# A change to a kernel

A Trainium2 kernel in raw Bass. Each change is traced through the code before it is run; then its result is given, and at the end why.

## The inputs

From the reference program:

~~~python
D_MODEL = 1024
BATCH = 1
SEQ = 1024
DEPTH = 1
DEC_BATCH = 8
DEC_SEQ = 8
PAST_LEN = 8192
PAGE_SIZE = 128
N_MEM = 256
MEM_HEADS = 4
MEM_DH = D_MODEL // MEM_HEADS
RET_HEADS = 4
RET_W = D_MODEL // 2
RET_DV = RET_W // RET_HEADS
RET_DK = RET_DV // 2
RET_QK = RET_HEADS * RET_DK
RET_CHUNK = 128
ROPE_BASE = 10000.0
RWKV_N = 64
RWKV_W = D_MODEL - RET_W
RWKV_HEADS = RWKV_W // RWKV_N
LORA_W = 64
LORA_A = 64
LORA_G = 128
LNX_EPS = 64e-5
N_RET_COLS = 2 * RET_QK + 2 * RET_W
N_RWKV_COLS = 3 * RWKV_W + LORA_W + LORA_A + LORA_G
N_IN_COLS = N_RET_COLS + N_RWKV_COLS
N_GROUPS = 4
EXP_PER_GROUP = 8
N_EXPERTS = N_GROUPS * EXP_PER_GROUP
TOP_K = 2
D_EXPERT = D_MODEL // 2
MOE_BLOCK = 128
EPS = 1e-6
kernel_name = 'hymba_retnet_rwkv7_hmoe_step'
~~~

The reference program's inputs, by name, type and shape:

~~~text
x_prompt: float32 [1, 1024, 1024]
x_sample: float32 [8, 8, 1024]
mem_prompt: float32 [1, 256, 1024]
state_ret: float32 [1, 8, 4, 64, 128]
state_rwkv: float32 [1, 8, 8, 64, 64]
state_shift: float32 [1, 8, 1792]
cache_mem_k: float32 [1, 8, 256, 4, 256]
cache_mem_v: float32 [1, 8, 256, 4, 256]
g_mix: float32 [1, 1024]
w_in: float32 [1, 1024, 3328]
ret_gn: float32 [1, 512]
rwkv_mu: float32 [1, 1792]
rwkv_w0: float32 [1, 512]
rwkv_w2: float32 [1, 64, 512]
rwkv_a0: float32 [1, 512]
rwkv_a2: float32 [1, 64, 512]
rwkv_g2: float32 [1, 128, 512]
rwkv_k_k: float32 [1, 512]
rwkv_k_a: float32 [1, 512]
rwkv_r_k: float32 [1, 8, 64]
rwkv_lnx_w: float32 [1, 512]
rwkv_lnx_b: float32 [1, 512]
w_out: float32 [1, 1024, 1024]
g_mem_q: float32 [1, 1024]
g_mem_kv: float32 [1, 1024]
w_mq: float32 [1, 1024, 1024]
w_mk: float32 [1, 1024, 1024]
w_mv: float32 [1, 1024, 1024]
w_mo: float32 [1, 1024, 1024]
g_ffn: float32 [1, 1024]
w_group_router: float32 [1, 1024, 4]
b_group_router: float32 [1, 4]
w_expert_router: float32 [1, 1024, 32]
b_expert_router: float32 [1, 32]
w_e_gate: float32 [1, 32, 1024, 512]
w_e_up: float32 [1, 32, 1024, 512]
w_e_down: float32 [1, 32, 512, 1024]
g_final: float32 [1024]
~~~

## The kernel

This version passes the check below. Parts that the changes do not touch are left out, as marked.

~~~python
from contextlib import ExitStack
import numpy as np
import concourse.bass as bass
from concourse import mybir
ALU = mybir.AluOpType
ACT = mybir.ActivationFunctionType
AX = mybir.AxisListType
F32 = mybir.dt.float32
I32 = mybir.dt.int32
U32 = mybir.dt.uint32
P = 128
D = 1024
KC = D // P
SEQ = 1024
DB, DS = 8, 8
NS = DB * DS
NT = SEQ // P
TILES = NT + 1
ROWS = TILES * P
PAST = 8192
NMEM, MH, MDH = 256, 4, 256
# ... lines 22 to 29 left out
NG, EPG = 4, 8
# ... lines 31 to 97 left out
class Core:
# ... lines 99 to 104 left out
    def end_phase(self):
        self.nc.clear_and_free_semaphores(list(self.sems.values()))
# ... lines 107 to 116 left out
        self.ident, self.i64 = sb("ident", [P, P]), sb("i64", [P, WN])
        self.lev = sb("lev", [P, LEVELS, CH])
        self.mset = sb("mset", [P, 2, 4, P])
        self.after = sb("after", [P, P])
# ... lines 121 to 129 left out
def phase_project(core, PS, odd_hi, odd_lo, w, mx):
    nc, d, sem = core.nc, core.dram, core.sem
    S_ = lambda n: sem("pj_" + n)
# ... lines 133 to 151 left out
    with ExitStack() as ctx:
# ... lines 153 to 164 left out
        with nc.Block() as block:
            @block.sync
            def _(sp):
# ... lines 168 to 180 left out
                def put(c, t):
# ... lines 182 to 188 left out
                    if t == NT:
                        sp.dma_start(d["out_shift_s"][:, cols], raw[DS - 1:NS:DS, 0:n]).then_inc(S_("raw_stored"), 16)
                def bring(c, t):
# ... lines 192 to 198 left out
                    if t == NT:
# ... lines 200 to 202 left out
                        sp.dma_start(up[0:NS:DS, b, 0:n], d["mu_shift"][:, cols]).then_inc(to, 16)
                def store(c, t):
# ... lines 205 to 211 left out
                    sp.dma_start(d["proj"][t * P:t * P + rows_of(t), col:col + width], out[0:rows_of(t), n % BUFS, 0:width]).then_inc(S_(f"stored{n % BUFS}"), 16)
                def load_constants():
                    sp.wait_ge(S_("w_split"), KC * NCH)
                    sp.wait_ge(S_("projected"), TILES * (NCH - 1))
                    with nc.allow_non_contiguous_dma(reason="small rows, once"):
                        for dst, src in mx.constants(d):
                            sp.dma_start(dst, src).then_inc(S_("mixer_consts"), 16)
# ... lines 219 to 446 left out
def phase_mixers(core, PS, mx):
# ... lines 448 to 455 left out
    with ExitStack() as ctx:
        sb = lambda n, s, t=F32: ctx.enter_context(nc.sbuf_tensor("mx_" + n, s, t))
        pin, rope, vec, wa, g2, ident, i64 = mx.pin, mx.rope, mx.vec, mx.wa, mx.g2, mx.ident, mx.i64
        lev, mset, after, chunk, dbias, cdec, seq, kdec = mx.lev, mx.mset, mx.after, mx.chunk, mx.dbias, mx.cdec, mx.seq, mx.kdec
# ... lines 460 to 501 left out
        S_ = lambda n: sem("mx_" + n)
        x_before = lambda i, l, g: 2 * (LEVELS - 1) * i + 2 * (l - 1) + g
        t_before = lambda i, l, g: 2 * LEVELS * i + 2 * l + g
        with nc.Block() as block:
# ... lines 506 to 565 left out
            def _(v):
                lk = Steps(v, S_("dve_own"))
                def keys(j):
# ... lines 569 to 738 left out
                def spread(h):
                    v.tensor_tensor(bx[:, h], bk[:, hw[h]].unsqueeze(1).to_broadcast([P, DB, WN]), over(seq[:], WN), ALU.mult).then_inc(S_("spread_dve"), 1)
# ... lines 741 to 761 left out
            def _(po):
# ... lines 763 to 797 left out
                def spread_values():
                    po.wait_ge(S_("Us_turns"), HP)
                    for h in range(RH):
                        po.tensor_tensor(vx[:, h], pin[0:NS, 0, OV:OV + RW][:, hv[h]].unsqueeze(1).to_broadcast([NS, DB, RDV]),
# ... lines 802 to 822 left out
            def _(act):
# ... lines 824 to 847 left out
                def decays(j):
# ... lines 849 to 854 left out
                    nch = DB if k else 2
                    act.activation(ex[:, 2], PS[:, 4, :], ACT.Exp, bias=dbias[:, k, 2:3])
                    act.activation(ex[:, 1], PS[:, 7, :], ACT.Exp, bias=dbias[:, k, 1:2], scale=-1.0)
                    act.activation(ex[:, 0], PS[:, 7, :], ACT.Exp, bias=dbias[:, k, 0:1])
                    if k:
                        act.activation(ex[:, 3], PS[:, 6, :], ACT.Exp, bias=dbias[:, k, 4:5])
                    act.activation(pc[:, j % 2, :, 0:nch], PS[:, 5, 0:HP * nch].rearrange("p (m c) -> p m c", m=HP), ACT.Exp,
# ... lines 862 to 967 left out
            def _(pe):
                def mm(out, a, b, start=True, stop=True):
                    return pe.matmul(out, a, b, start=start, stop=stop, skip_group_check=True)
                def turn_qk(j):
                    pe.wait_ge(S_("qk_ready"), j + 1)
                    for n in range(4):
                        ins = pe.transpose(PS[:, 4, n * P:(n + 1) * P], qk[:, 2 * n:2 * n + 2, :].rearrange("p h n -> p (h n)"), ident[:])
                    ins.then_inc(S_("qkT"), 1)
                def turn_lora(j):
                    pe.wait_ge(S_("lora_act"), j + 1)
                    for n in range(2):
                        ins = pe.transpose(PS[:, 5, n * P:(n + 1) * P], lora[:, n * P:(n + 1) * P], ident[:])
# ... lines 980 to 996 left out
                def decays(j):
# ... lines 998 to 1006 left out
                    n = DB if k else 2
# ... lines 1008 to 1025 left out
                def turn(i):
# ... lines 1027 to 1029 left out
                    for n, t in enumerate((A_, B_, R_, K_)):
                        if n == 2 and i >= 1:
                            pe.wait_ge(S_("y_copied"), i)
                        for m in range(HP):
                            ins = pe.transpose(PS[:, n, m * P:(m + 1) * P], stage[:, i % 2, t, m * P:(m + 1) * P], ident[:])
                        ins.then_inc(S_("turned"), 1)
                def retention_sample():
                    r = slice(0, NS)
                    pe.wait_ge(S_("decays"), NT + 1)
                    pe.wait_ge(S_("Ss_loaded"), 32)
                    for m in range(RP):
                        for b in range(DB):
                            for q in range(PR):
                                ins = mm(PS[:, 6 + q, m * NS + b * DS:m * NS + (b + 1) * DS], Ss[rows[q], m, b, :], qkT[rows[q], m, b * DS:(b + 1) * DS])
                    ins.then_inc(S_("oT_done"), 1)
                def retention_sample_out():
                    r = slice(0, NS)
                    pe.wait_ge(S_("oT_ready"), 1)
                    for m in range(RP):
                        for q in range(PR):
                            h = 2 * m + q
                            mm(PS[r, 5, hv[h]], oT[:, (q * RP + m) * NS:(q * RP + m + 1) * NS], ident[:], stop=False)
# ... lines 1052 to 1192 left out
                for m in range(HP):
                    for b in range(DB):
                        ins = pe.transpose(PS[:, m, b * WN:(b + 1) * WN], Sv[:, b, 2 * m:2 * m + 2, :].rearrange("p h k -> p (h k)"), ident[0:WN, 0:WN])
# ... lines 1196 to 1201 left out
                r = slice(0, NS)
# ... lines 1203 to 1207 left out
                for m in range(HP):
                    for b in range(DB):
                        for q in range(PR):
                            ins = mm(PS[rows[q], 4, m * P:(m + 1) * P].rearrange("p (x t) -> p x t", x=2)[:, :, b * DS:(b + 1) * DS],
                                     Us[rows[q], m, b, :], TQ[rows[q], 0:2, m, b * DS:(b + 1) * DS])
# ... lines 1213 to 1217 left out
                for m in range(HP):
                    mm(PS[r, 5, m * P:(m + 1) * P], AU(m, 0), ident[:], start=m == 0, stop=False)
                for m in range(HP):
                    mm(PS[r, 4, m * P:(m + 1) * P], AU(m, 1), ident[:], start=m == 0, stop=False)
# ... lines 1222 to 1245 left out
                for m in range(HP):
# ... lines 1247 to 1250 left out
                    for b in range(DB):
# ... lines 1252 to 1256 left out
                for m in range(HP):
                    ins = pe.transpose(PS[0:WN, 4, m * P:(m + 1) * P], U[:, 2 * NT % 3, m, :], ident[:])
                ins.then_inc(S_("U_turns"), 1)
def phase_attention(core, PS, routed, raw):
    nc, d, sem = core.nc, core.dram, core.sem
    S_ = lambda n: sem("at_" + n)
# ... lines 1263 to 1265 left out
    MT = NMEM // P
# ... lines 1267 to 1271 left out
    with ExitStack() as ctx:
# ... lines 1273 to 1276 left out
        slots = sb("slots", [P, DB, MT, D])
        Vm = sb("v", [P, MT, D])
        with ExitStack() as first:
            kT = first.enter_context(nc.sbuf_tensor("at_kT", [P, KC, NMEM], F32))
# ... lines 1281 to 1287 left out
        M, before = sb("M", [P, TILES, NE]), sb("before", [P, TILES + 1, NE])
        s = sb("s", [P, 12, TILES])
        og, tg, sel = sb("og", [P, TILES, NG]), sb("tg", [P, TILES, NG]), sb("sel", [P, TILES, EPG, NG])
# ... lines 1291 to 1296 left out
        gkv, g, ident, expo = sb("gkv", [P, KC]), sb("g", [P, KC]), sb("ident", [P, P]), sb("expo", [P, 2])
        with ExitStack() as first:
            ring = first.enter_context(nc.sbuf_tensor("at_ring", [P, RING, PIECE, D], F32))
        qT, p = sb("qT", [P, KC, P]), sb("p", [P, MH, NMEM])
        bT, hn = sb("bT", [P, KC, P]), sb("hn", [P, D])
        o_hi, o_lo = sb("o_hi", [P, KC, P], F32R), sb("o_lo", [P, KC, P], F32R)
        mem = mk = h[:, 0:MT]
        qz = Vm[:].rearrange("p m (c t) -> p (m c) t", c=MH)
# ... lines 1305 to 1310 left out
        def own_head(hd, bank):
            return two(bank)[:, 2 * hd:2 * hd + 2, :].rearrange("p c (b x) -> p c b x", x=MH * DS)[:, :, :, hd * DS:(hd + 1) * DS]
        h_bank = lambda i: (4, 6, 0)[min(i, 2)]
        hnT = lambda i: qT if i < NT - 1 else bT
# ... lines 1315 to 1322 left out
        with nc.Block() as block:
            @block.sync
            def _(sp):
# ... lines 1326 to 1353 left out
                sp.dma_start(mem, d["mem_prompt"][0].rearrange("(p m) n -> p m n", m=MT)).then_inc(S_("mem_loaded"), 16)
                load_piece(WK, 0)
                sp.dma_start(ident[:], d["ident"]).then_inc(S_("small"), 16)
# ... lines 1357 to 1365 left out
                with nc.allow_non_contiguous_dma(reason="small"):
                    for dst, src in [(wr[:, :, 0:NG], d["w_group_router"][0].rearrange("(p c) n -> p c n", p=P)),
# ... lines 1368 to 1370 left out
                        sp.dma_start(dst, src).then_inc(S_("consts"), 16)
                for j in range(NPC):
                    load_piece(W_OUT, j)
                sp.wait_ge(S_("k_ready"), MT)
                sp.dma_start(d["out_mk"].rearrange("(p m) n -> p m n", m=MT), mk).then_inc(S_("mk_stored"), 16)
# ... lines 1376 to 1378 left out
                sp.wait_ge(S_("k_turned"), MT)
# ... lines 1380 to 1384 left out
                for t in range(TILES):
# ... lines 1386 to 1388 left out
                    if t == 0:
                        sp.wait_ge(S_("v_ready"), MT)
                        sp.dma_start(d["out_mv"].rearrange("(p m) n -> p m n", m=MT), Vm[:]).then_inc(S_("mv_stored"), 16)
                    if t + 3 < TILES:
                        load_mixed(t + 3)
                        load_x(t + 3)
                    if 1 <= t <= 3:
# ... lines 1396 to 1403 stand in the diff
                    if i == NT - 2:
                        sp.wait_ge(S_("queried"), TILES)
                        for dst, src in ((strict[:], d["upper"]), (cnt_c[:], d["count"]), (valid[:], d["valid"]), (token[:], d["token"])):
# ... lines 1407 to 1415 stand in the diff
                store_h2(NT)
                store_hn(NT)
                for b in range(HB):
                    sp.wait_ge(S_(f"h_stored{b}"), 16 * 2 * (TILES // HB))
                sp.wait_ge(S_("hn_stored"), 16 * TILES)
# ... lines 1421 to 1423 left out
            def _(po):
                po.memset(expo[:], -0.5).then_inc(S_("expo"), 1)
                po.wait_ge(S_("expo"), 1)
                po.wait_ge(S_("mem_ms"), 1)
                po.tensor_tensor(st[:, 8:10], st[:, 6:8], expo[:], ALU.pow).then_inc(S_("mem_rstd"), 1)
                def rstd_of(kind, par, count):
                    po.wait_ge(S_(kind + "_ms"), count)
                    po.tensor_tensor(rstd_c(par), ms_c(par), expo[:, 0:1], ALU.pow).then_inc(S_(kind + "_rstd"), 1)
                rstd_of("front", 0, 1)
                rstd_of("front", 0, 2)
                for i in range(NT):
                    if i + 2 < TILES:
                        rstd_of("front", 0, i + 3)
                    rstd_of("back", 1, i + 1)
                po.wait_ge(S_("valued"), NT)
                po.memset(Vm[:], 0.0).then_inc(S_("qz_zero"), 1)
                po.wait_ge(S_("qz_zero"), 1)
                po.wait_ge(S_("qT"), TILES)
                for hd in range(MH):
                    dst = qz[:, 2 * hd:2 * hd + 2, :].rearrange("p c (b x) -> p c b x", x=MH * DS)[:, :, :, hd * DS:(hd + 1) * DS]
                    po.tensor_copy(dst, qT[:, 2 * hd:2 * hd + 2, 0:NS].rearrange("p c (b t) -> p c b t", t=DS)).then_inc(S_("qz"), 1)
                rstd_of("back", 1, TILES)
            @block.vector
            def _(v):
                lk = Steps(v, S_("dve"))
                def low(a, j):
                    n = piece(a, j)
                    lo, hi = home[a % 2][1], home[a % 2][0]
                    v.wait_ge(S_("high"), n + 1)
                    ks = slice(PIECE * j, PIECE * (j + 1))
# ... lines 1454 to 1463 left out
                def mem_turned(m):
                    v.wait_ge(S_("mem_turned"), m + 1)
                    v.tensor_tensor(Vm[:, m].rearrange("p (c t) -> p c t", t=P), two(2 * m), gkv[:].unsqueeze(2).to_broadcast([P, KC, P]), ALU.mult).then_inc(S_("mem_gained"), 1)
                def mem_low(m):
                    v.wait_ge(S_("mem_high"), m + 1)
                    v.tensor_tensor(a_lo[:, m], Vm[:, m].rearrange("p (c t) -> p c t", t=P), as_f32(a_hi[:, m]), ALU.subtract).then_inc(S_("memT"), 1)
# ... lines 1470 to 1502 left out
                    v.wait_ge(S_("h_high"), i + 1)
                    n = P if i < NT else NS
                    to = a_lo[:, par] if i < NT else a_hi[:, par, :, NS:P]
                    v.tensor_tensor(to, two(h_bank(i))[:, :, 0:n], as_f32(a_hi[:, par, :, 0:n]), ALU.subtract).then_inc(S_("hT"), 1)
                def maxima(i, n, bank):
# ... lines 1508 to 1514 stand in the diff
                def divide(i, n):
                    v.wait_ge(S_("exps"), i + 1)
                    lk(v.reciprocal(st[:, 24:24 + n], st[:, 20:20 + n]))
                    v.tensor_tensor(p[:, 0:n, :], p[:, 0:n, :], st[:, 24:24 + n].unsqueeze(2).to_broadcast([P, n, NMEM]), ALU.mult).then_inc(S_("p_ready"), 1)
                def o_low(i):
                    v.wait_ge(S_("o_high"), i + 1)
                    v.tensor_tensor(o_lo[:], two(6), as_f32(o_hi[:]), ALU.subtract).then_inc(S_("oT"), 1)
                def hn_turned(i):
# ... lines 1523 to 1525 left out
                    else:
                        v.wait_ge(S_("valued"), NT)
                    v.tensor_copy(hnT(i)[:], two(hn_bank(i))).then_inc(S_("hnT"), 1)
                def logits(i):
                    v.wait_ge(S_("routed"), i + 1)
                    v.tensor_tensor(L[:, i], PS[:, lg_bank(i), 0:NR], br[:], ALU.add).then_inc(S_("lg_ready"), 1)
# ... lines 1532 to 1548 left out
                def pick(dst, src, best, t, n):
# ... lines 1550 to 1553 left out
                    lk(tt(dst, t, bc(s[:, 11, 0:NT].unsqueeze(2), NT, n), ALU.is_equal))
                def prompt_choices():
                    pr = slice(0, NT)
                    v.wait_ge(S_("tables"), 16 * 4)
                    v.wait_ge(S_("lg_ready"), NT)
                    v.memset(ones[:], 1.0)
                    gl = L[:, pr, 0:NG]
                    pick(og[:, pr], gl, s[:, 0, pr], tg[:, pr], NG)
                    tt(tg[:, pr], gl, bc(s[:, 0, pr].unsqueeze(2), NT, NG), ALU.subtract).then_inc(S_("g_shift"), 1)
# ... lines 1563 to 1567 left out
                    tt(s[:, 3, pr], s[:, 2, pr], s[:, 1, pr], ALU.subtract).then_inc(S_("e_shift"), 1)
# ... lines 1569 to 1578 left out
                def prompt_places():
                    pr = slice(0, NT)
                    v.wait_ge(S_("ranks"), 1)
                    b = PS[:, RANKS, 0:NT * NE].rearrange("p (t e) -> p t e", e=NE)
                    for k in range(2):
                        ins = tt(tmp[:, k, pr], b, flat(O[:, k, pr]), ALU.mult)
                    lk(ins)
                    lk(red(rank[:, :, pr], tmp[:, :, pr], AX.X, ALU.add))
                    for k in range(2):
                        ps = slice(k * TILES, k * TILES + NT)
                        tt(at_slot[:, ps], bc(rank[:, k, pr].unsqueeze(2), NT, CAP), bc(slot_no.unsqueeze(1), NT, CAP), ALU.is_equal).then_inc(S_("placed"), 1)
                        tt(of_block[:, ps], flat(O[:, k, pr]), bc(token[:, pr].unsqueeze(2), NT, NE), ALU.mult).then_inc(S_("placed"), 1)
                    for k in range(2):
                        ins = tt(tmp[:, k, pr], flat(O[:, k, pr]), bc(eid.unsqueeze(1), NT, NE), ALU.mult)
                    lk(ins)
                    red(expert[:, :, pr], tmp[:, :, pr], AX.X, ALU.add)
                    v.wait_ge(S_("exps_p"), 1)
                    weights(pr, tg[:, pr])
# ... lines 1597 to 1602 left out
                def pick_one(dst, src, best, t, n, scale=None):
# ... lines 1604 to 1607 left out
                    if scale is None:
                        return v.tensor_scalar(dst, t, top, None, ALU.is_equal)
                    return v.tensor_scalar(dst, t, top, scale, ALU.is_equal, ALU.mult)
                def sample_places():
                    at = lambda j: s[:, j, NT:TILES]
                    gl = L[:, NT, 0:NG]
                    v.wait_ge(S_("lg_ready"), TILES)
                    lk(pick_one(og[:, NT], gl, at(0), tg[:, NT], NG, valid[:, NT:TILES]))
                    v.tensor_scalar(tg[:, NT], gl, at(0), None, ALU.subtract).then_inc(S_("g_shift"), 1)
                    lk(tt(sel[:, NT], L[:, NT, NG:NR].rearrange("p (g e) -> p e g", g=NG), bc(og[:, NT].unsqueeze(1), EPG, NG), ALU.mult))
                    lk(red(el[:, NT], sel[:, NT], AX.X, ALU.add))
                    lk(pick_one(o1[:, NT], el[:, NT], at(1), te[:, NT], EPG))
                    lk(v.scalar_tensor_tensor(el[:, NT], o1[:, NT], -1e30, el[:, NT], ALU.mult, ALU.add))
                    lk(pick_one(o2[:, NT], el[:, NT], at(2), te[:, NT], EPG))
# ... lines 1622 to 1625 left out
                    tt(at(3), at(2), at(1), ALU.subtract).then_inc(S_("e_shift"), 1)
# ... lines 1627 to 1641 left out
                    weights(slice(NT, TILES), tg[:, NT:TILES])
                    v.wait_ge(S_("table"), 1)
                    v.tensor_copy(slot_tok[:], PS[:, TABLE, 0:NE])
                v.wait_ge(S_("mem_loaded"), 16)
                for m in range(MT):
# ... lines 1647 to 1649 left out
                for m in range(MT):
                    mem_turned(m)
                low(WK, 0)
                for m in range(MT):
# ... lines 1654 to 1667 left out
                v.tensor_scalar(Vm[:, 0], flat2(0), st[:, 8:9], None, ALU.mult).then_inc(S_("v_ready"), 1)
# ... lines 1669 to 1684 left out
                for i in range(NT):
                    maxima(i, MH, 4)
                    if i >= 1:
                        back_row(i - 1)
                    divide(i, MH)
# ... lines 1690 to 1694 left out
                        front(i + 2)
                    o_low(i)
                    if i >= 1:
                        logits(i - 1)
                    if i + 2 < TILES:
# ... lines 1700 to 1713 stand in the diff
                        dst = slice(gq * NS // 2, (gq + 1) * NS // 2)
# ... lines 1715 to 1720 stand in the diff
                logits(NT)
                sample_places()
            @block.scalar
            def _(act):
                def high(a, j):
# ... lines 1726 to 1739 left out
                def mem_high(m):
                    act.wait_ge(S_("mem_gained"), m + 1)
                    act.copy(a_hi[:, m], Vm[:, m].rearrange("p (c t) -> p c t", t=P)).then_inc(S_("mem_high"), 1)
# ... lines 1743 to 1771 left out
                def query_turned(i):
# ... lines 1773 to 1779 left out
                    act.copy(qT[:], two(4)).then_inc(S_("qT"), 1)
                def exps(i, n, bank):
                    act.wait_ge(S_("nmax"), i + 1)
                    if i:
                        act.wait_ge(S_("p_turned"), i)
                    for j in range(n):
                        ins = act.activation(p[:, j, :], PS[:, bank + j // 2, j % 2 * NMEM:(j % 2 + 1) * NMEM], ACT.Exp,
                                             bias=st[:, 16 + j:17 + j], scale=SC, accum_out=st[:, 20 + j:21 + j])
                    ins.then_inc(S_("exps"), 1)
                def p_turned(i):
                    act.wait_ge(S_("p_turned"), i + 1)
                    if i:
                        act.wait_ge(S_("valued"), i)
                    act.copy(bT[:], two(6)).then_inc(S_("pT"), 1)
                def o_high(i):
                    act.wait_ge(S_("valued"), i + 1)
# ... lines 1796 to 1801 left out
                for m in range(MT):
# ... lines 1803 to 1810 left out
                for m in range(MT):
# ... lines 1812 to 1817 left out
                act.activation(Vm[:, 1], flat2(2), ACT.Copy, scale=st[:, 9:10]).then_inc(S_("v_ready"), 1)
# ... lines 1819 to 1828 left out
                for i in range(NT):
                    exps(i, MH, 4)
                    query_rows(i + 1)
                    p_turned(i)
                    o_high(i)
                    query_turned(i + 1)
# ... lines 1835 to 1844 stand in the diff
                        act.wait_ge(S_("os_turned"), 1)
                    act.copy(rows[:], flat2((2, 4)[gq])).then_inc(S_("os_rows"), 1)
                    act.wait_ge(S_("os_turned"), gq + 1)
                    act.wait_ge(S_("attended"), NT)
# ... lines 1849 to 1854 stand in the diff
                act.activation(s[:, 4, NT:TILES], s[:, 3, NT:TILES], ACT.Exp).then_inc(S_("exps_s"), 1)
            def turn(pe, src, bank):
                for c in range(KC):
                    ins = pe.transpose(PS[:, bank + c // 4, c % 4 * P:c % 4 * P + P], src[:, c * P:(c + 1) * P], ident[:])
                return ins
# ... lines 1860 to 1865 left out
            def project(pe, a, j, bank, hi, lo):
                for c in range(PIECE * j, PIECE * (j + 1)):
                    for hf in range(2):
                        ins = terms(pe, PS[:, bank + hf, :], hi, lo, home[a % 2], c, slice(hf * 512, hf * 512 + 512), c == 0, c == KC - 1)
                return ins
            @block.tensor
            def _(pe):
                def memory(a, j):
                    pe.wait_ge(S_("split"), piece(a, j) + 1)
                    for m in range(MT):
                        ins = project(pe, a, j, (4 if a == WK else 0) + 2 * m, a_hi[:, m], a_lo[:, m])
                    ins.then_inc(S_("wk_used" if a == WK else "wv_used"), 1)
                def turn_keys(m):
                    pe.wait_ge(S_("k_ready"), MT)
# ... lines 1880 to 1887 left out
                def output(t):
# ... lines 1889 to 1891 left out
                    else:
                        pe.wait_ge(S_("v_ready"), MT)
# ... lines 1894 to 1924 left out
                def scores(i):
                    pe.wait_ge(S_("qT"), i + 1)
                    for hd in range(MH):
                        for c in range(2):
                            ins = pe.matmul(PS[:, 4 + hd // 2, hd % 2 * NMEM:(hd % 2 + 1) * NMEM], qT[:, 2 * hd + c, :], kT[:, 2 * hd + c, :],
                                            start=c == 0, stop=c == 1)
                    ins.then_inc(S_("scores"), 1)
                def turn_p(i):
                    pe.wait_ge(S_("p_ready"), i + 1)
                    turn(pe, p[:].rearrange("p h m -> p (h m)"), 6).then_inc(S_("p_turned"), 1)
                def values(i):
                    pe.wait_ge(S_("pT"), i + 1)
                    for cc in range(KC):
                        for m in range(MT):
                            ins = pe.matmul(PS[:, 6 + cc // 4, cc % 4 * P:cc % 4 * P + P], Vm[:, m, cc * P:(cc + 1) * P], bT[:, cc // 2 * 2 + m, :],
                                            start=m == 0, stop=m == MT - 1)
                    ins.then_inc(S_("valued"), 1)
                def turn_hn(i):
                    pe.wait_ge(S_("hn_ready"), i + 1)
                    turn(pe, hn, hn_bank(i)).then_inc(S_("hn_turned"), 1)
                def router(i):
                    pe.wait_ge(S_("hnT"), i + 1)
                    for k in range(KC):
                        ins = pe.matmul(PS[:, lg_bank(i), 0:NR], hnT(i)[:, k, :], wr[:, k, :], start=k == 0, stop=k == KC - 1)
                    ins.then_inc(S_("routed"), 1)
                def attend(i):
                    if i == 0:
                        pe.wait_ge(S_("split"), NPC * 5)
                    if i < NT:
                        pe.wait_ge(S_("oT"), i + 1)
                        if i:
                            pe.wait_ge(S_("lg_ready"), i)
                    else:
                        pe.wait_ge(S_("os_low"), 2 * MH)
# ... lines 1959 to 1988 stand in the diff
                def prompt_ranks():
                    pe.wait_ge(S_("M_ready"), 1)
                    pe.matmul(PS[:, RANKS, 0:NT * NE], strict[:], M[:, 0:NT].rearrange("p t e -> p (t e)"), start=True, stop=False)
                    pe.wait_ge(S_("before_ready"), 1)
                    pe.matmul(PS[:, RANKS, 0:NT * NE], ones[:], before[:, 0:NT].rearrange("p t e -> p (t e)"), start=False, stop=True)
# ... lines 1994 to 1999 left out
                prompt_pairs = [k * TILES + t for k in range(2) for t in range(NT)]
                sample_pairs = [k * TILES + NT for k in range(2)]
                def table(pairs):
                    for i in pairs:
                        ins = pe.matmul(PS[:, TABLE, 0:NE], at_slot[:, i, :], of_block[:, i, :], start=i == prompt_pairs[0], stop=i == sample_pairs[1])
                    return ins
                pe.wait_ge(S_("mem_loaded"), 16)
                pe.wait_ge(S_("small"), 16 * 3)
                for m in range(MT):
                    turn(pe, mem[:, m], 2 * m).then_inc(S_("mem_turned"), 1)
                pe.wait_ge(S_("memT"), MT)
# ... lines 2011 to 2030 left out
                for i in range(NT):
                    scores(i)
                    queries(i + 1)
                    if i >= 1:
                        turn_hn(i - 1)
                    turn_p(i)
                    turn_q(i + 1)
                    values(i)
                    if i >= 1:
# ... lines 2040 to 2073 stand in the diff
                pe.wait_ge(S_("placed"), 8)
                table(sample_pairs).then_inc(S_("table"), 1)
PIECES = (("w_e_gate", 0), ("w_e_gate", 1), ("w_e_up", 0), ("w_e_up", 1), ("w_e_down", 0), ("w_e_down", 1))
PW = 2048
counts_of = lambda PS: PS[:, 7, 64:64 + NE]
# ... lines 2079 to 2081 left out
def phase_experts(core, PS, routed, raw, over_raw, over_at, split, final):
    nc, d, sem = core.nc, core.dram, core.sem
    S_ = lambda n: sem("ex_" + n)
# ... lines 2085 to 2088 left out
    with ExitStack() as ctx:
# ... lines 2090 to 2122 left out
        ident = sb("ident", [P, P])
# ... lines 2124 to 2138 left out
        def turn_rows(pe, bf):
            for c in range(KC):
                ins = pe.transpose(PS[:, c // 4, c % 4 * P:c % 4 * P + P], xg[:, bf, c * P:(c + 1) * P], ident[:])
            return ins
        def turn_h(pe):
            for c in range(HC):
                ins = pe.transpose(PS[:, HT, c * P:(c + 1) * P], h[:, c * P:(c + 1) * P], ident[:])
# ... lines 2146 to 2155 left out
        with nc.Block() as block:
            @block.sync
            def _(sp):
                sp.dma_start(ident[:], d["ident"]).then_inc(S_("ident"), 16)
# ... lines 2160 to 2196 left out
                def store(t, src, done, count):
                    sp.wait_ge(S_(done), count)
                    dst = d["y_p"][t * P:(t + 1) * P, :] if t < NT else d["y_s"]
                    sp.dma_start(dst, src[0:rows[t], t]).then_inc(S_("stored"), 16)
# ... lines 2201 to 2207 left out
            def _(po):
# ... lines 2209 to 2239 left out
                for n, t in enumerate(ROOTS):
                    r = slice(0, rows[t])
# ... lines 2242 to 2244 left out
            def _(pe):
                pe.wait_ge(S_("ident"), 16)
# ... lines 2247 to 2250 left out
                def gate_up_piece(j, par, count):
                    pe.wait_ge(S_("w_split"), count)
                    for k in range(4):
                        c = 4 * (j % 2) + k
                        cols = slice(k * DE, (k + 1) * DE)
# ... lines 2256 to 2258 left out
                def down_piece(n, j):
# ... lines 2260 to 2262 left out
                    for k in range(2):
                        c = 2 * (j - 4) + k
                        for hf in range(2):
                            cols = slice(k * D + hf * 512, k * D + hf * 512 + 512)
                            ins = three(PS[:, out_bank(n) + hf, :], (hi[:, c, :], lo[:, c, :]), (w_hi(w)[:, cols], w_lo(w)[:, cols]),
# ... lines 2268 to 2306 left out
                def over(j):
# ... lines 2308 to 2325 left out
                    for hf in range(2):
                        for c in range(HC):
                            ins = pe.matmul(PS[:, OUT + hf, :], hT[:, c, :], over_raw[:, 4 + c // 2, c % 2 * D + hf * 512:c % 2 * D + hf * 512 + 512],
# ... lines 2329 to 2334 left out
                for n, t in enumerate(ON_PE):
                    halves = [slice(hf * 512, hf * 512 + 512) for hf in range(2)]
                    for cols in halves:
                        pe.matmul(pair_of(t)[:, cols], ident[:], h_rows[:, t, cols], start=True, stop=False)
# ... lines 2339 to 2344 left out
            def _(v):
# ... lines 2346 to 2393 left out
                def over_lists(j):
                    at = Steps(v, S_("ov_dve"), j * 10)
# ... lines 2396 to 2400 left out
                    at(tt(own, bc(start.unsqueeze(1), NOVER, NE), bc(ovn.unsqueeze(2), NOVER, NE), ALU.is_le))
                    at(tt(own, own, bc(eid.unsqueeze(1), NOVER, NE), ALU.mult))
                    at(red(of[:], own, AX.X, ALU.max))
                    v.tensor_copy(over_list[:], of[:]).then_inc(S_("ov_list"), 1)
                    at(v.tensor_scalar(slot_i[:], pairs(dest[:]), CAP - 1, None, ALU.bitwise_and))
                    at(v.tensor_scalar(block_i[:], pairs(dest[:]), CAP.bit_length() - 1, None, ALU.logical_shift_right))
                    at(v.tensor_copy(slot_f[:], slot_i[:]))
                    at(v.tensor_copy(block_f[:], block_i[:]))
                    at(tt(in_over, bc(block_f[:].unsqueeze(2), PAIRS, NOVER), bc(block_no.unsqueeze(1), PAIRS, NOVER), ALU.is_equal))
                    for k in range(2):
                        ps = slice(k * TILES, (k + 1) * TILES)
                        at(tt(of_over[:, ps], in_over[:, ps], bc(token[:].unsqueeze(2), TILES, NOVER), ALU.mult))
# ... lines 2413 to 2415 left out
                    assert at.n == 10
# ... lines 2417 to 2460 left out
                for n, t in enumerate(ON_PE):
                    for k in range(2):
                        v.tensor_scalar(dg[:, n, k, :], ident[:], comb[:, k, t:t + 1], None, ALU.mult).then_inc(S_("dg"), 1)
                over_blocks(v, over)
                def add(t):
                    r = slice(0, rows[t])
# ... lines 2467 to 2476 left out
                def scaled(t):
                    r = slice(0, rows[t])
# ... lines 2479 to 2590 left out
def build(nc, dram):
    with ExitStack() as ctx:
        core = Core(nc, ctx, dram)
        PS = ctx.enter_context(nc.psum_tensor("banks", [P, 8, 512], F32))
        F32R = mybir.dt.float32r
        with ExitStack() as mixing:
# ... lines 2597 to 2599 left out
            mx = MixerInputs(lambda n, s, t=F32: mixing.enter_context(nc.sbuf_tensor("mx_" + n, s, t)))
# ... lines 2601 to 2624 left out
SCRATCH = {"proj": ((ROWS, NIN), F32), "mu_shift": ((DB, NRW), F32), "pm": ((ROWS + 8, NRW), F32), "mixed": ((ROWS, D), F32), "h2": ((ROWS, D), F32),
           "hn": ((ROWS, D), F32), "blocks": ((NBLK * P, D), F32)}
INPUTS = ["w_in", "g_mix"]
OUTPUTS = [
    ("y_p", (SEQ, D)), ("y_s", (NS, D)),
    ("out_ret_p", (RH, RDK, RDV)), ("out_rwkv_p", (WH, WN, WN)), ("out_shift_p", (1, NRW)),
    ("out_ret_s", (DB, RH, RDK, RDV)), ("out_rwkv_s", (DB, WH, WN, WN)), ("out_shift_s", (DB, NRW)),
    ("out_mk", (NMEM, D)), ("out_mv", (NMEM, D)),
# ... lines 2633 to 2640 left out
def arrays_of(inputs):
# ... lines 2642 to 2650 left out
    a["state_shift"] = np.ascontiguousarray(np.asarray(inputs["state_shift"])).reshape(P, DB * NRW // P)
    a["mu_rows"] = np.ascontiguousarray(np.broadcast_to(np.asarray(inputs["rwkv_mu"]), (DB, NRW))).reshape(P, DB * NRW // P)
# ... lines 2653 to 2655 left out
    k = a["cache_mem_k"].reshape(DB, P, NMEM // P, KC, P)
    a["cache_mem_k"] = np.ascontiguousarray(k.transpose(0, 4, 3, 2, 1)).reshape(DB, P, KC * NMEM)
    a.update(shape_constants())
    return a
def kernel(**inputs):
# ... lines 2661 to 2667 left out
    order = [("y_p", (1, SEQ, D)), ("y_s", (DB, DS, D)), ("out_ret_p", (1, 1, RH, RDK, RDV)), ("out_rwkv_p", (1, 1, WH, WN, WN)),
             ("out_shift_p", (1, 1, NRW)), ("out_mk", (1, 1, NMEM, MH, MDH)), ("out_mv", (1, 1, NMEM, MH, MDH)),
             ("out_ret_s", (1, DB, RH, RDK, RDV)), ("out_rwkv_s", (1, DB, WH, WN, WN)), ("out_shift_s", (1, DB, NRW))]
    return tuple(got[n].reshape(s) for n, s in order)
~~~

## The check

Each version is built for the chip and then run in the instruction-level simulator with its race detector on. The run must end, and the outputs must be finite and agree with the reference within bounds. A version can fail by a data race, a semaphore race, a deadlock, NaN or inf, wrong values, a read of memory that it has not written, or a refusal by the build. The simulator fills memory that was never written with NaN and refuses most reads of bytes that still belong to an earlier tile. The race detector takes semaphore waits and drains, with what follows from them, as order. Queue order serves between TensorE's matmuls and transposes, except in the row-tile case below; on another engine it does not order a compute instruction's write after an earlier compute instruction's read, whatever the distance. It also counts as data races, when nothing orders them, two engines on one PSUM bank and 32-partition quadrant, reads included; two matmuls from different row tiles of one tiling mode into one bank and quadrant; and two Pool instructions in which different Q7 cores both read or both write the same 16 partitions, the cores being counted from each operand's start partition. A wait on an engine's compute instruction covers its earlier compute instructions. Most reads of SBUF or PSUM bytes last written under another tensor's name are refused, padding included.

## Change 1, to the kernel above

~~~diff
--- before.py
+++ after.py
@@ -1396,8 +1396,16 @@
                         load_piece(WO, t - 1)
                     if t + 3 >= TILES:
                         load_h1(t + 3 - TILES)
+                def load_values(gq):
+                    sp.wait_ge(S_("keys_used"), gq + 1)
+                    for b in range(4 * gq, 4 * gq + 4):
+                        sp.dma_start(slots[:, b], d["cache_mem_v"][0, b].rearrange("(p m) h n -> p m (h n)", m=MT)).then_inc(S_(f"values{b}"), 16)
                 for i in range(NT):
+                    if i == NT - 1:
+                        load_values(0)
                     store_h2(i)
+                    if i == NT - 1:
+                        load_values(1)
                     store_hn(i)
                     if i + 3 < TILES:
                         load_h1(i + 3)
@@ -1407,9 +1415,6 @@
                             sp.dma_start(dst, src).then_inc(S_("tables"), 16)
                         for b in range(DB):
                             sp.dma_start(slots[:, b].rearrange("p m n -> p (m n)"), d["cache_mem_k"][b]).then_inc(S_(f"keys{b}"), 16)
-                for b in range(DB):
-                    sp.wait_ge(S_("keys_used"), b + 1)
-                    sp.dma_start(slots[:, b], d["cache_mem_v"][0, b].rearrange("(p m) h n -> p m (h n)", m=MT)).then_inc(S_(f"values{b}"), 16)
                 sp.wait_ge(S_("os_done"), 2)
                 for j in range(len(PIECES)):
                     sp.dma_start(raw[:, j], expert_piece(d, j, 0)).then_inc(S_("weights"), 16)
@@ -1508,7 +1513,7 @@
                     if i < NT:
                         v.wait_ge(S_("scores"), i + 1)
                     else:
-                        v.wait_ge(S_("keys_used"), DB)
+                        v.wait_ge(S_("keys_used"), 2)
                     src = PS[:, bank:bank + 2, :].rearrange("p a (b m) -> p (a b) m", m=NMEM)[:, 0:n, :]
                     lk(v.tensor_reduce(st[:, 12:12 + n], src, AX.X, ALU.max))
                     v.tensor_scalar(st[:, 16:16 + n], st[:, 12:12 + n], -SC, None, ALU.mult).then_inc(S_("nmax"), 1)
@@ -1700,14 +1705,13 @@
                         h_low(i + 2)
                     back_sum(i)
                 back_row(NT - 1)
+                maxima(NT, 2, 6)
                 hn_turned(NT - 1)
+                divide(NT, 2)
                 logits(NT - 1)
+                v.wait_ge(S_("p_turned"), TILES)
+                v.tensor_copy(bT[:, 0:4, :], PS[:, 7, :].rearrange("p (c t) -> p c t", t=P)).then_inc(S_("pT"), 1)
                 prompt_choices()
-                maxima(NT, 2, 6)
-                divide(NT, 2)
-                v.wait_ge(S_("p_turned"), TILES)
-                v.tensor_copy(bT[:, 0:4, :], PS[:, 0, :].rearrange("p (c t) -> p c t", t=P)).then_inc(S_("pT"), 1)
-                prompt_places()
                 for gq in range(2):
                     v.wait_ge(S_("os_high"), 4 * gq + 4)
                     for hd in range(MH):
@@ -1715,6 +1719,7 @@
                         low = slice(NS + gq * NS // 2, NS + (gq + 1) * NS // 2)
                         v.tensor_tensor(o_hi[:, 2 * hd:2 * hd + 2, low].rearrange("p c (b t) -> p c b t", t=DS), own_head(hd, (6, 2)[gq]),
                                         as_f32(o_hi[:, 2 * hd:2 * hd + 2, dst]).rearrange("p c (b t) -> p c b t", t=DS), ALU.subtract).then_inc(S_("os_low"), 1)
+                prompt_places()
                 back_sum(NT)
                 back_row(NT)
                 hn_turned(NT)
@@ -1835,10 +1840,6 @@
                     if i + 2 < TILES:
                         h_high(i + 2)
                 exps(NT, 2, 6)
-                act.wait_ge(S_("g_shift"), 1)
-                act.activation(tg[:, 0:NT], tg[:, 0:NT], ACT.Exp)
-                act.wait_ge(S_("e_shift"), 1)
-                act.activation(s[:, 4, 0:NT], s[:, 3, 0:NT], ACT.Exp).then_inc(S_("exps_p"), 1)
                 for gq in range(2):
                     act.wait_ge(S_("os_done"), gq + 1)
                     if gq:
@@ -1849,6 +1850,10 @@
                     for hd in range(MH):
                         dst = slice(gq * NS // 2, (gq + 1) * NS // 2)
                         act.copy(o_hi[:, 2 * hd:2 * hd + 2, dst].rearrange("p c (b t) -> p c b t", t=DS), own_head(hd, (6, 2)[gq])).then_inc(S_("os_high"), 1)
+                act.wait_ge(S_("g_shift"), 1)
+                act.activation(tg[:, 0:NT], tg[:, 0:NT], ACT.Exp)
+                act.wait_ge(S_("e_shift"), 1)
+                act.activation(s[:, 4, 0:NT], s[:, 3, 0:NT], ACT.Exp).then_inc(S_("exps_p"), 1)
                 act.wait_ge(S_("g_shift"), 2)
                 act.activation(tg[:, NT:TILES], tg[:, NT:TILES], ACT.Exp)
                 act.wait_ge(S_("e_shift"), 2)
@@ -1959,30 +1964,34 @@
                     for j in range(NPC):
                         ins = project(pe, WO, j, 2, o_hi, o_lo if i < NT else None)
                     ins.then_inc(S_("attended"), 1)
-                def sample_scores(b):
-                    pe.wait_ge(S_(f"keys{b}"), 16)
-                    if b == 0:
+                strip = lambda b: slice(b % 4 * MH * DS, (b % 4 + 1) * MH * DS)
+                def sample_scores(gq):
+                    batches = range(4 * gq, 4 * gq + 4)
+                    if gq == 0:
                         pe.wait_ge(S_("qz"), MH)
                         pe.wait_ge(S_("oT"), NT)
-                    r, col = b % 4 * MH * DS, b // 4 * NMEM
-                    keys = slots[:, b].rearrange("p m n -> p (m n)").rearrange("p (c n) -> p c n", n=NMEM)
+                    for b in batches:
+                        pe.wait_ge(S_(f"keys{b}"), 16)
                     for c in range(KC):
-                        ins = pe.matmul(PS[r:r + MH * DS, 6, col:col + NMEM], qz[:, c, b * MH * DS:(b + 1) * MH * DS], keys[:, c, :],
-                                        start=c == 0, stop=c == KC - 1)
+                        for b in batches:
+                            keys = slots[:, b].rearrange("p m n -> p (m n)").rearrange("p (c n) -> p c n", n=NMEM)
+                            ins = pe.matmul(PS[strip(b), 6, gq * NMEM:(gq + 1) * NMEM], qz[:, c, b * MH * DS:(b + 1) * MH * DS], keys[:, c, :],
+                                            start=c == 0, stop=c == KC - 1)
                     ins.then_inc(S_("keys_used"), 1)
-                def sample_values(b):
-                    pe.wait_ge(S_(f"values{b}"), 16)
-                    if b == 0:
+                def sample_values(gq):
+                    batches = range(4 * gq, 4 * gq + 4)
+                    if gq == 0:
                         pe.wait_ge(S_("h2_ready"), NT)
-                    if b == 4:
+                    else:
                         pe.wait_ge(S_("qT"), TILES)
-                    gq, r = b // 4, b % 4 * MH * DS
+                    for b in batches:
+                        pe.wait_ge(S_(f"values{b}"), 16)
                     for hf in range(2):
                         for m in range(MT):
-                            at = gq * MT + m
-                            ins = pe.matmul(PS[r:r + MH * DS, (2, 4)[gq] + hf, :], bT[:, at, r:r + MH * DS], slots[:, b, m, hf * 512:hf * 512 + 512],
-                                            start=m == 0, stop=m == MT - 1)
-                    return ins
+                            for b in batches:
+                                ins = pe.matmul(PS[strip(b), (2, 4)[gq] + hf, :], bT[:, gq * MT + m, strip(b)], slots[:, b, m, hf * 512:hf * 512 + 512],
+                                                start=m == 0, stop=m == MT - 1)
+                    ins.then_inc(S_("os_done"), 1)
                 def turn_outputs(gq):
                     pe.wait_ge(S_("os_rows"), gq + 1)
                     turn(pe, rows, (6, 2)[gq]).then_inc(S_("os_turned"), 1)
@@ -2040,34 +2049,26 @@
                         router(i - 1)
                     if i + 2 < TILES:
                         turn_h(i + 2)
+                    if i == NT - 1:
+                        sample_scores(0)
                     attend(i)
-                for b in range(DB):
-                    sample_scores(b)
-                    if b == 1:
-                        turn_hn(NT - 1)
-                    if b == 3:
-                        router(NT - 1)
+                sample_scores(1)
+                turn_hn(NT - 1)
+                router(NT - 1)
                 pe.wait_ge(S_("p_ready"), TILES)
-                pe.wait_ge(S_("lg_ready"), NT)
                 for gq in range(2):
                     for m in range(MT):
-                        ins = pe.transpose(PS[:, 0, (gq * MT + m) * P:(gq * MT + m + 1) * P], p[:, gq, m * P:(m + 1) * P], ident[:])
+                        ins = pe.transpose(PS[:, 7, (gq * MT + m) * P:(gq * MT + m + 1) * P], p[:, gq, m * P:(m + 1) * P], ident[:])
                 ins.then_inc(S_("p_turned"), 1)
+                pe.wait_ge(S_("pT"), TILES)
+                sample_values(0)
+                turn_outputs(0)
+                sample_values(1)
+                turn_outputs(1)
                 prompt_ranks()
-                pe.wait_ge(S_("pT"), TILES)
-                for b in range(4):
-                    ins = sample_values(b)
-                ins.then_inc(S_("os_done"), 1)
+                attend(NT)
                 pe.wait_ge(S_("placed"), 4)
-                table(prompt_pairs[0:5])
-                turn_outputs(0)
-                for b in range(4, DB):
-                    ins = sample_values(b)
-                ins.then_inc(S_("os_done"), 1)
-                table(prompt_pairs[5:10])
-                turn_outputs(1)
-                table(prompt_pairs[10:16])
-                attend(NT)
+                table(prompt_pairs)
                 turn_hn(NT)
                 router(NT)
                 sample_ranks()
~~~

### Trace

1. The diff in order.
   - Sync: the per-batch V load loop (`keys_used` b+1) becomes `load_values(gq)`, called around `store_h2(NT - 1)`. It touches `slots`, `keys_used` and `values{b}`.
   - Vector `maxima`: the last wait goes from `DB` to 2.
   - Vector tail: `maxima(NT, 2, 6)`, `divide` and the `pT` copy move ahead of `prompt_choices()`. The copy reads bank 7 instead of bank 0. `prompt_places()` moves after the `os_low` loop.
   - Scalar: the prompt `g_shift`/`e_shift` exponentials move after the `os_high` copies.
   - Tensor: `sample_scores` and `sample_values` take a group of four batches and interleave strips in banks 6, 2/3 and 4/5.
   - Tensor loop and tail: `sample_scores(0)` goes before `attend(NT - 1)`. The p transposes go to bank 7 and lose the `lg_ready` NT wait. `prompt_ranks` and `attend(NT)` are reordered, and the table is one call.
   - Pool: no hunk.

2. `keys_used` counts. It now increments once per group, so it reaches 2. `load_values(0)` waits for 1, `load_values(1)` for 2, and `maxima(NT)` for 2. Group 0 covers batches 0..3 and group 1 covers 4..7. The increment sits on the group's last matmul, and a wait on it covers that group's earlier matmuls. Each `values{b}` gets one 16. The counts agree.

3. Interleaved accumulation. Could b=1's `start` destroy b=0's partial sum in bank 6? Strips are partitions 0-31, 32-63, 64-95 and 96-127. The Trainium skill's PSUM page states that `first_mm` clears bits over the bank times the written quadrants, so four groups in four quadrants are independent. Group 1 uses columns 256..511 after group 0 has stopped, and group 0's data stay while only its bits clear. `sample_values` writes the same strips in banks 2/3 and 4/5 and closes the same way. All contractions use 128 partitions, so there is no pair of row tiles.

4. Bank 7. `maxima(NT, 2, 6)` takes `[:, 0:2]` of 256-column pieces, which is bank 6 alone, and `exps` uses `bank + j // 2` = 6 for j = 0, 1. The transposes write bank 7 columns 0..511. The last readers of bank 7 in the loop are `o_high` and `o_low` of tile 7, and `sample_scores(0)` waits `oT` >= 8, the increment of `o_low(7)`. `turn_outputs(0)` later writes banks 6 and 7, after PE waits `pT` >= TILES. These accesses are ordered. The definition of `lg_bank` is left out, so the dropped `lg_ready` wait cannot be settled for that bank.

5. `bT` reuse. `hnT(7)` is `bT`, read by `router(7)`. The DVE `pT` copy comes after `p_turned` >= 9, which PE raises after `router(7)`, and after `logits(7)`, which waits `routed`. Overwriting is ordered.

6. The moved `sample_scores(0)`: can its first wait be met at its new place? PE at i = 7 runs `scores(7)`, `queries(8)`, `turn_hn(6)`, `turn_p(7)`, `turn_q(8)`, `values(7)`, `router(6)`, then `sample_scores(0)`, then `attend(7)`. The wait is `pe.wait_ge(S_("qz"), MH)`, value 4.

7. Who raises `qz`? Pool alone, in `for hd in range(MH)`, after `rstd_of("front", 0, 1)`, `rstd_of("front", 0, 2)` and then `for i in range(NT)`. Its trips, in program order:
   - i = 0: `rstd_of("front", 0, 3)`, then `rstd_of("back", 1, 1)`.
   - i = 3: front 6, then back 4.
   - i = 6: front 9, then back 7.
   - i = 7: 9 < 9 is false, so only `rstd_of("back", 1, 8)`.
   After that come `valued` >= 8, the memset, `qT` >= 9 and the four `qz` copies. So `qz` needs `back_ms` >= 8 first, because `rstd_of` begins with `po.wait_ge(S_(kind + "_ms"), count)`.

8. Who raises `back_ms` for the eighth time? The body of `back_sum` is left out. The printed calls are one `back_sum(i)` per trip of the DVE loop, at its end, plus `back_sum(NT)` in the tail, and the Pool's counts are one per tile up to 9. The back statistic feeds `back_row(i)` and `hn_turned(i)`, the normalised row after the attention output is added. `back_sum(7)` thus takes the product that PE forms in banks 2/3 in `attend(7)`, whose completion is `ins.then_inc(S_("attended"), 1)`. The eighth `attended` comes only from `attend(7)`.

9. Could another route supply the eighth `back_ms` earlier? Tile 8's `back_sum(NT)` is the ninth call, in the tail after the `os_low` loop, so it cannot come first. An off-by-one seed is not consistent with the last `rstd_of("back", 1, TILES)` against nine calls. For comparison, the passing order runs `attend(7)` at the end of trip 7 and waits on `qz` only afterwards, so Pool's back 8 is satisfied by then.

10. The cycle by hand. PE holds at `qz` >= 4 with `attended` = 7. DVE finishes `o_low(7)` and then has no attended product for tile 7, so `back_ms` stays 7. Pool sits at `back_ms` >= 8 before its memset, so `qz` stays 0. PE's queue is in order, so `attend(7)` cannot pass the wait. Sync also stops: `load_values(0)` waits `keys_used` >= 1, which `sample_scores(0)` would raise. No other engine raises `qz`.

11. Remaining places, briefly. The keys are issued at i = 6 after `queried` >= 9, which `queries(8)` raises before the stall. Scalar's later prompt exponentials wait for `g_shift` 1, raised in `prompt_choices` before the DVE `os_low` loop. DVE does not wait there for `exps_p`, since `prompt_places` follows the loop. `attend(NT)` waits `os_low` >= 8, raised before `prompt_places`. Table matmuls wait `placed` >= 4, raised after `ranks`. No second cycle appears.

12. Weighing. The strip interleaving and bank 7 accesses close on the quadrant rule and on `oT`/`pT`. The cycle PE(`qz`) → Pool(`back_ms` 8) → DVE tile 7 → PE(`attend(7)`) holds on every schedule, with only the body of `back_sum` unprinted. The unseen `lg_bank` would matter only later. The forecast is a hang in the last prompt trip of the attention phase.

Verdict before the run: it deadlocks (chance of passing: 4 in 100).

### Result

The version deadlocked.

~~~text
DeadlockException: Deadlock detected!
simulate(): machine quiescent with 8 timeline(s) still parked — deadlock:
  Core 0: PE waits for PL, PL waits for DVE, DVE waits for PE.
  The program has branches, so an instruction said to be still to come may never run.
  Core 0: PE is stuck at I-12910 (EventSemaphore, just before kernel.py:1978): at_qz (Sem155) is 0 and must be >= 4. PL I-9881 (TensorCopy, kernel.py:1449) would add 1, but comes 3 instructions after I-9876, where PL is stuck; 3 more instructions would add to it.
  Core 0: PL is stuck at I-9876 (TensorTensor, kernel.py:1436): at_back_ms (Sem150) is 7 and must be >= 8. DVE I-10262 (TensorScalarPtr, kernel.py:1468) would add 1, but comes 4 instructions after I-10256, where DVE is stuck; 1 more instruction would add to it.
  Core 0: DVE is stuck at I-10256 (TensorTensor, kernel.py:1540): at_attended (Sem176) is 7 and must be >= 8. PE I-12994 (Matmult, kernel.py:1870) would add 1, but comes 83 instructions after I-12910, where PE is stuck; 1 more instruction would add to it.
  Core 0: ACT is stuck at I-10749 (EventSemaphore, just before kernel.py:1791): at_nmax (Sem171) is 8 and must be >= 9. DVE I-10268 (TensorScalarPtr, kernel.py:1519) would add 1, but comes 7 instructions after I-10256, where DVE is stuck.
  Core 0: SP is stuck at I-9807 (DMACopy, kernel.py:1402): at_keys_used (Sem134) is 0 and must be >= 1. PE I-12944 (Matmult, kernel.py:1978) would add 1, but comes 34 instructions after I-12910, where PE is stuck; 1 more instruction w
~~~

## Trying a fix

Step 10 found this cycle: PE parks at at_qz 0 of 4, Pool at at_back_ms 7 of 8, DVE at at_attended 7 of 8. The repair moves Pool's eighth back wait behind its qz work, so the early sample_scores(0) stays.

~~~diff
--- before.py
+++ after.py
@@ -1440,5 +1440,6 @@
                     if i + 2 < TILES:
                         rstd_of("front", 0, i + 3)
-                    rstd_of("back", 1, i + 1)
+                    if i < NT - 1:
+                        rstd_of("back", 1, i + 1)
                 po.wait_ge(S_("valued"), NT)
                 po.memset(Vm[:], 0.0).then_inc(S_("qz_zero"), 1)
@@ -1448,4 +1449,5 @@
                     dst = qz[:, 2 * hd:2 * hd + 2, :].rearrange("p c (b x) -> p c b x", x=MH * DS)[:, :, :, hd * DS:(hd + 1) * DS]
                     po.tensor_copy(dst, qT[:, 2 * hd:2 * hd + 2, 0:NS].rearrange("p c (b t) -> p c b t", t=DS)).then_inc(S_("qz"), 1)
+                rstd_of("back", 1, NT)
                 rstd_of("back", 1, TILES)
             @block.vector
~~~

The qz copies now need only valued 8 and qT 9, both fed by PE work ahead of sample_scores(0). Back 8 then follows attend(7), and both back counts stay in order. The memset of Vm loses the order that back 8 gave it, which matters for the out_mv store if its wait is late. Left-out banks such as lg_bank, and the reordered tail, could hide a race. A pass is more likely than not. Chance of passing: 77 in 100.

The patched version passed the check.

Pool's earlier waits, up to `back_ms` 7, still stand ahead of the `qz` copies as well; `attend(6)` feeds that last one, ahead of the moved block. The run confirms the cure: the deadlock is gone, and the check reports no race on `Vm`, the risk that the forecast named, though the patched version was not run on a chip. It keeps `sample_scores(0)` early. The price is that Pool's eighth back `pow`, and `back_row(7)` behind it, now follow the memset and the `qz` copies. Placing `sample_scores(0)` after `attend(i)` would also break the cycle, at the cost of that early place.

## Why change 1 failed

The deciding rule is in the code: each queue runs in order, and every instruction that would still raise these counts comes after the place where its own queue is parked. Before the change, `attend(7)` stood ahead of the wait on `qz` in PE's queue, so Pool's loop could finish first. On a chip the same unsatisfiable semaphore waits would hang; the Trainium skill's page "Debugging Trainium Hangs" lists such waits as a cause of hangs.

The trace in hindsight. The forecast was right, and by the real cause. Steps 7, 8 and 10 decided it, and they hold. Step 8 inferred from the call sites that `back_sum`, whose body is left out, waits for `attended`; the message settles that DVE does wait for it. Step 4 left the bank given by `lg_bank` open, and the failing run stopped before the p transposes. The patched version keeps those transposes and the dropped `lg_ready` wait, and passed the check, so no race showed there.

To carry over. When work is moved earlier on one engine's queue, follow each of its waits to the engine that raises the semaphore. Then check every wait standing before that increment in that queue, to see whether any needs, directly or through another engine, the work now placed behind the moved block.
